# A change to a kernel

A Trainium2 kernel in Tile. Each change is traced through the code before it is run; then its result is given, and at the end why.

## The inputs

From the reference program:

~~~python
D_MODEL = 2048
BATCH = 1
SEQ = 256
DEPTH = 1
PE_DIM = 256
MIX_WIDTH = D_MODEL
ML_WIDTH = MIX_WIDTH // 2
ML_HEADS = 4
ML_DV = ML_WIDTH // ML_HEADS
ML_DQK = ML_DV // 2
ML_QK = ML_HEADS * ML_DQK
ML_CONV = 4
ML_CHUNK = 64
HG_WIDTH = MIX_WIDTH - ML_WIDTH
HG_EXPAND = 128
HG_HEADS = HG_WIDTH // HG_EXPAND
HG_DV = HG_WIDTH // HG_HEADS
HG_FDIM = HG_HEADS * HG_EXPAND
HG_CHUNK = 64
EPS = 1e-6
SPLIT_SIZES = (ML_QK, ML_QK, ML_WIDTH, ML_WIDTH, ML_WIDTH, ML_HEADS, ML_HEADS,
               HG_FDIM, HG_FDIM, HG_WIDTH, HG_WIDTH)
IN_COLS = sum(SPLIT_SIZES)
PLE_DIM = 256
CHUNK = 128
SGU_GROUPS = 8
SGU_GROUP_DIM = 128
SGU_WIDTH = SGU_GROUPS * SGU_GROUP_DIM
SB_HEADS = 8
SB_HEAD_DIM = 128
SB_WIDTH = SB_HEADS * SB_HEAD_DIM
Q_BLOCK = 128
FFN_HIDDEN = ((8 * D_MODEL + 3 * 256 - 1) // (3 * 256)) * 256
IN_COLS_2 = 2 * SGU_WIDTH + 3 * SB_WIDTH + 2 * D_MODEL
_drawn_inputs = setup_inputs
def setup_inputs(seed=0):
    out = dict(first_inputs(seed))
    for name, value in second_inputs(seed + 1).items():
        if name != "x":
            out[name + "_2"] = value
    return out
def setup_inputs(seed=0):
    import zlib
    import numpy as np
    out = dict(_drawn_inputs(seed))
    spreads = {}
    factors = {'conv_b': 8.0,
     'ml_b_i': 64.0,
     'ml_norm_w': 5.791,
     'hg_norm_w': 3.029,
     'pe_norm_w': 6.096,
     'sgu_norm_g_2': 5.029,
     'q_norm_g_2': 8.0,
     'k_norm_g_2': 8.0,
     'ple_norm_g_2': 25.233,
     'b_s_2': 2.701}
    for name, (base, spread) in spreads.items():
        noise = np.random.default_rng([zlib.crc32(name.encode()), seed]).standard_normal(out[name].shape)
        drawn = base * np.exp(spread * noise) if base else spread * noise
        out[name] = __import__('jax').numpy.asarray(drawn.astype(out[name].dtype))
    for name, factor in factors.items():
        out[name] = (out[name] * factor).astype(out[name].dtype)
    return out
~~~

## The kernel

This version passes the check below. Parts that the changes do not touch are left out, as marked.

~~~python
from contextlib import ExitStack
import numpy as np
import concourse.bacc as _bacc
import concourse.bass as bass
import concourse.tile as _tile
from concourse import mybir
from concourse.bass_utils import run_bass_kernel_spmd
F32 = mybir.dt.float32
F32R = mybir.dt.float32r
U8 = mybir.dt.uint8
AF = mybir.ActivationFunctionType
ALU = mybir.AluOpType
AX = mybir.AxisListType
D = 2048
S = 256
KD = D // 128
EPS = 1e-6
FFN = 5632
NBLK = FFN // 512
SLOT = 1036
QSCALE = 128.0 ** -0.5
CST = {}
_o = 0
for _n, _w in (
    ("norm", 16), ("fin", 16), ("attn", 16), ("pe", 16), ("ffn", 16), ("ple", 16),
    ("mln", 8), ("hgn", 8), ("cw", 32), ("cb", 8), ("lb", 16), ("qg", 1), ("kg", 1), ("sg", 8),
):
    CST[_n] = (_o, _w)
    _o += _w
NCST = _o
def emit(tc, a, stages="ABCDEFGH", dbg=None):
    nc = tc.nc
    ctx = ExitStack()
    with ctx:
        _emit(tc, nc, ctx, a, stages, dbg or (lambda name, ap: None))
def _emit(tc, nc, ctx, a, stages, dbg):
    PE, ACT, DVE, POOL = nc.tensor, nc.scalar, nc.vector, nc.gpsimd
    const = ctx.enter_context(tc.tile_pool(name="const", bufs=1))
    wraw = ctx.enter_context(tc.tile_pool(name="wraw", bufs=3))
    wsp = ctx.enter_context(tc.tile_pool(name="wsp", bufs=3))
    slots = ctx.enter_context(tc.tile_pool(name="slots", bufs=24))
    bigs = ctx.enter_context(tc.tile_pool(name="bigs", bufs=4))
    tiny = ctx.enter_context(tc.tile_pool(name="tiny", bufs=4))
    psm = ctx.enter_context(tc.tile_pool(name="psm", bufs=4, space=bass.MemoryType.PSUM))
    psa = ctx.enter_context(tc.tile_pool(name="psa", bufs=4, space=bass.MemoryType.PSUM))
    cnt = [0]
    def nm(s):
        cnt[0] += 1
        return f"{s}{cnt[0]}"
    def slot(shape, dt=F32):
        return slots.tile([128] + list(shape), dt, tag="slot", name=nm("slot"))
    def big(shape, dt=F32):
        return bigs.tile([128] + list(shape), dt, tag="big", name=nm("big"))
    def small(n, p=128, tag="t32"):
        return tiny.tile([p, n], F32, tag=tag, name=nm("tiny"))
    def mmps():
        return psm.tile([128, 512], F32, tag="mm", name=nm("mm"))
    def aux(shape=(512,), p=128):
        return psa.tile([p] + list(shape), F32, tag="aux", name=nm("aux"))
    def bc(ap, n, axis):
        ap = ap.unsqueeze(axis)
        shape = list(ap.shape)
        shape[axis] = n
        return ap.to_broadcast(shape)
    def split_chunk(raw, n, ncols, k0, first):
        hi = wsp.tile([128, n, ncols], F32R, tag="hi", name=nm("hi"))
        lo = wsp.tile([128, n, ncols], F32R, tag="lo", name=nm("lo"))
        ACT.copy(hi, raw[:, k0:k0 + n])
        DVE.tensor_tensor(lo, raw[:, k0:k0 + n], hi.bitcast(F32), op=ALU.subtract)
        return hi, lo
    def units_of(w, g, ncols, nk, fine=False):
        nu = nk // 4 if nk >= 4 else 1
        per = min(nk, 4)
        for u in (range(nu) if not isinstance(g, tuple) else g[1]):
            gi = g if not isinstance(g, tuple) else g[0]
            with tc.high_priority():
                raw = wraw.tile([128, per, ncols], F32, tag="raw", name=nm("raw"))
                src = w[gi, u].rearrange("p (k n) -> p k n", n=ncols)
                if fine and u == 0:
                    for k in range(per):
                        nc.sync.dma_start(out=raw[:, k], in_=src[:, k])
                else:
                    nc.sync.dma_start(out=raw, in_=src)
            step = 1 if (fine and u == 0) else 2
            for k0 in range(0, per, step):
                with tc.high_priority():
                    hi, lo = split_chunk(raw, step, ncols, k0, False)
                for k in range(step):
                    yield u * 4 + k0 + k, hi[:, k], lo[:, k]
    class Act:
        def __init__(self, nk):
            self.hi = [None] * (nk // 4 if nk >= 4 else 1)
            self.lo = [None] * len(self.hi)
        def get(self, k):
            return self.hi[k // 4][:, k % 4], self.lo[k // 4][:, k % 4]
        def new(self, c, n=4):
            self.hi[c] = slot([n, 256], F32R)
            self.lo[c] = slot([n, 256], F32R)
            return self.hi[c], self.lo[c]
    def group(w, g, act, nk, ncols=512, T=False, fine=False, base=0):
        ps = [mmps(), mmps()]
        us = list(g[1]) if isinstance(g, tuple) else None
        n = 0
        total = nk if us is None else len(us) * 4
        for k, wh, wl in units_of(w, g, ncols, nk, fine):
            xh, xl = act.get(k - base)
            s, e = n == 0, n == total - 1
            n += 1
            if T:
                for c in range(ncols // 128):
                    o = ps[c // 2][:, (c % 2) * 256:(c % 2) * 256 + 256]
                    cs = slice(c * 128, c * 128 + 128)
                    st = s and c % 2 == 0
                    PE.matmul(o, lhsT=wh[:, cs], rhs=xh, start=st, stop=False)
                    PE.matmul(o, lhsT=wh[:, cs], rhs=xl, start=False, stop=False)
                    PE.matmul(o, lhsT=wl[:, cs], rhs=xh, start=False, stop=e and c % 2 == 1)
            else:
                for t in range(2):
                    ts = slice(t * 128, t * 128 + 128)
                    o = ps[t][:, 0:ncols]
                    PE.matmul(o, lhsT=xh[:, ts], rhs=wh, start=s, stop=False)
                    PE.matmul(o, lhsT=xh[:, ts], rhs=wl, start=False, stop=False)
                    PE.matmul(o, lhsT=xl[:, ts], rhs=wh, start=False, stop=e)
        return ps
    act = {}
    xT = Act(16)
    cst = const.tile([128, NCST], F32, name="cst")
    nc.gpsimd.dma_start(out=cst, in_=a["cst"])
    def cc(n, i=0, w=1):
        return cst[:, CST[n][0] + i:CST[n][0] + i + w]
    def load_act(act, c, src, n, gain=None):
        raw = slot([n, 256])
        nc.sync.dma_start(out=raw, in_=src.rearrange("p (k t) -> p k t", t=256))
        hi, lo = act.new(c, n)
        if gain is None:
            ACT.copy(hi, raw)
            DVE.tensor_tensor(lo, raw, hi.bitcast(F32), op=ALU.subtract)
        else:
            for k in range(n):
                gk = cc(gain, c * 4 + k)
                ACT.activation(hi[:, k], raw[:, k], AF.Copy, scale=gk)
                DVE.scalar_tensor_tensor(lo[:, k], raw[:, k], gk, hi[:, k].bitcast(F32),
                                         op0=ALU.mult, op1=ALU.subtract)
    res = [const.tile([128, D], F32, name=f"res{t}") for t in range(2)]
    with tc.high_priority():
        load_act(xT, 0, a["xT"][0], 4, "norm")
    ones = const.tile([128, 128], F32, name="ones")
    POOL.memset(ones, 1.0)
    ident = const.tile([128, 128], F32, name="ident")
    POOL.affine_select(out=ident, in_=ones, pattern=[[-1, 128]], compare_op=ALU.is_equal,
                       fill=0.0, base=0, channel_multiplier=1)
    upper = const.tile([128, 128], F32, name="upper")
    POOL.affine_select(out=upper, in_=ones, pattern=[[1, 128]], compare_op=ALU.is_ge,
                       fill=0.0, base=0, channel_multiplier=-1)
    strict = const.tile([128, 128], F32, name="strict")
    POOL.affine_select(out=strict, in_=ones, pattern=[[1, 128]], compare_op=ALU.is_ge,
                       fill=0.0, base=-1, channel_multiplier=-1)
    nones = const.tile([128, 128], F32, name="nones")
    POOL.memset(nones, -1.0)
    nlower = const.tile([128, 128], F32, name="nlower")
    POOL.affine_select(out=nlower, in_=nones, pattern=[[-1, 128]], compare_op=ALU.is_ge,
                       fill=0.0, base=-1, channel_multiplier=1)
    nhalf = const.tile([128, 1], F32, name="nhalf")
    POOL.memset(nhalf, -0.5)
    negsel = const.tile([4, 4, 128], F32, name="negsel")
    POOL.affine_select(out=negsel, in_=bc(nones[0:4], 4, 1), pattern=[[-1, 4], [0, 128]],
                       compare_op=ALU.is_equal, fill=0.0, base=0, channel_multiplier=1)
    LV = (1, 2, 4, 8, 16, 32, 64)
    bmask = const.tile([128, len(LV), 64], U8, name="bmask")
    for i, h in enumerate(LV):
        nb = 64 // h
        m = tiny.tile([128, 64], F32, tag="m64", name=nm("m64"), bufs=2)
        m3 = m.rearrange("p (b i) -> p b i", i=h)
        POOL.affine_select(out=m3, in_=ones[:, 0:64].rearrange("p (b i) -> p b i", i=h),
                           pattern=[[-2 * h, nb], [0, h]], compare_op=ALU.is_ge,
                           fill=0.0, base=0, channel_multiplier=1)
        POOL.affine_select(out=m3, in_=m3, pattern=[[2 * h, nb], [0, h]], compare_op=ALU.is_ge,
                           fill=0.0, base=h - 1, channel_multiplier=-1)
        POOL.tensor_copy(bmask[:, i], m)
    rmask = const.tile([128, 4, 64], F32, name="rmask")
    POOL.memset(rmask, 1.0)
    POOL.memset(rmask[:, :, 0:1], 0.0)
    ifb = const.tile([128, 8], F32, name="ifb")
    nc.gpsimd.dma_start(out=ifb, in_=a["ifb"].to_broadcast([128, 8]))
    def rsqrt_mean(out, ss, n):
        ms = small(out.shape[-1])
        ms = ms[:, 0:out.shape[-1]]
        DVE.tensor_scalar(ms, ss, 1.0 / n, EPS, op0=ALU.mult, op1=ALU.add)
        POOL.tensor_tensor(out, ms, nhalf.to_broadcast(list(out.shape)), op=ALU.pow)
    def row_stats(parts):
        ss = small(2)
        DVE.tensor_reduce(ss, parts, axis=AX.X, op=ALU.add)
        r = const.tile([128, 2], F32, name=nm("rstd"))
        rsqrt_mean(r, ss, D)
        return r
    def bcast_row(r):
        dg = tiny.tile([128, 2, 128], F32, tag="dg", name=nm("dg"), bufs=1)
        for t in range(2):
            DVE.tensor_scalar(dg[:, t], ident, r[:, t:t + 1], None, op0=ALU.mult)
        p = aux()
        PE.matmul(p[:, 0:256], lhsT=ones, rhs=dg.rearrange("p a b -> p (a b)"), start=True, stop=True)
        rb = const.tile([128, 256], F32, name=nm("rb"))
        DVE.tensor_copy(rb, p[:, 0:256])
        return rb
    def new_parts():
        return const.tile([128, 2, 4], F32, name=nm("parts"))
    def square_sum(out, src):
        junk = tiny.tile([128, 512], F32, tag="junk", name=nm("junk"), bufs=2)
        ACT.activation(junk, src, AF.Square, accum_out=out)
    def transpose_split(act, c, srcs, gain=None, gi=0, n=4):
        hi, lo = act.new(c, n)
        for k0 in range(0, n, 2):
            p = aux([2, 256])
            for k in range(2):
                for t in range(2):
                    PE.transpose(p[:, k, t * 128:t * 128 + 128],
                                 srcs[t][:, (k0 + k) * 128:(k0 + k) * 128 + 128], ident)
            if gain is None:
                ACT.copy(hi[:, k0:k0 + 2], p)
                DVE.tensor_tensor(lo[:, k0:k0 + 2], p, hi[:, k0:k0 + 2].bitcast(F32), op=ALU.subtract)
            else:
                for k in range(2):
                    gk = cc(gain, gi + k0 + k)
                    ACT.activation(hi[:, k0 + k], p[:, k], AF.Copy, scale=gk)
                    DVE.scalar_tensor_tensor(lo[:, k0 + k], p[:, k], gk, hi[:, k0 + k].bitcast(F32),
                                             op0=ALU.mult, op1=ALU.subtract)
    def head_rstd(src, nh, dh):
        sq = tiny.tile([128, nh, dh], F32, tag="junk", name=nm("sq"), bufs=2)
        ACT.activation(sq, src, AF.Square)
        ss = small(nh, tag="hss")
        DVE.tensor_reduce(ss, sq, axis=AX.X, op=ALU.add)
        r = small(nh, tag="hrs")
        rsqrt_mean(r, ss, dh)
        return r
    wA, wV = a["w_a"], a["w_v"]
    ps = group(wA, 0, xT, 16, T=True, fine=True) if False else None
    first = True
    def a_rest():
        with tc.high_priority():
            for c in range(1, 4):
                load_act(xT, c, a["xT"][c], 4, "norm")
        for t in range(2):
            nc.gpsimd.dma_start(out=res[t], in_=a["x"][t * 128:t * 128 + 128, :])
    a_rest()
    pp = new_parts()
    for t in range(2):
        for n in range(4):
            square_sum(pp[:, t, n:n + 1], res[t][:, n * 512:n * 512 + 512])
    rs1 = row_stats(pp)
    rb1 = bcast_row(rs1)
    rb1b = bc(rb1, 2, 1)
    lbt = const.tile([128, 8], F32, name="lbt")
    oml = const.tile([128, 8], F32, name="oml")
    l0, l1 = cc("lb", 0, 8), cc("lb", 8, 8)
    lmx = small(8)
    DVE.tensor_tensor(lmx, l0, l1, op=ALU.max)
    le = small(16, tag="t16")
    DVE.tensor_tensor(le[:, 0:8], l0, lmx, op=ALU.subtract)
# ... lines 259 to 265 left out
    DVE.tensor_scalar(oml, lbt, -1.0, 1.0, op0=ALU.mult, op1=ALU.add)
    def evac_T(ps, dst, rb):
        for j in range(2):
            DVE.tensor_tensor(dst[:, 2 * j:2 * j + 2], ps[j].rearrange("p (a b) -> p a b", a=2), rb, op=ALU.mult)
    ft, qt = [], []
    for gi in range(2):
        ps = group(wA, gi, xT, 16, T=True, fine=(gi == 0))
        f = slot([4, 256])
        evac_T(ps, f, rb1b)
        ft.append(f)
    for gi in range(2):
        ps = group(wA, 2 + gi, xT, 16, T=True)
        f = slot([4, 256])
        evac_T(ps, f, rb1b)
        qt.append(f)
    dbg("ft0", ft[0]); dbg("qt0", qt[0])
    AT = []
    def hgrn_scores(hf):
# ... lines 284 to 297 left out
        for t in range(2):
            p = aux([4, 128])
            for h in range(4):
                ts = slice(t * 128, t * 128 + 128)
                PE.matmul(p[:, h], lhsT=kk[:, h, ts], rhs=q[:, h, ts], start=True, stop=True)
            DVE.tensor_tensor(at[:, t], p, bc(ident, 4, 1), op=ALU.mult)
        for i, hl in enumerate(LV):
            nb = 1024 // (2 * hl)
            X = slot([4, 256])
            def v(ap):
                return ap.rearrange("p a b -> p (a b)").rearrange("p (n two h) -> p n two h", two=2, h=hl)
            Xv, cv, kv, qv = v(X), v(c), v(kk), v(q)
            last = cv[:, :, 0, hl - 1:hl]
            if hl < 64:
                xf = X.rearrange("p a b -> p (a b)").rearrange("p (n w) -> p n w", w=2 * hl)
                cf = c.rearrange("p a b -> p (a b)").rearrange("p (n w) -> p n w", w=2 * hl)
                DVE.tensor_tensor(xf, cf, last.to_broadcast([128, nb, 2 * hl]), op=ALU.subtract)
                ACT.activation(Xv[:, :, 1], Xv[:, :, 1], AF.Exp)
            else:
                DVE.tensor_tensor(Xv[:, :, 0], cv[:, :, 0], last.to_broadcast([128, nb, hl]), op=ALU.subtract)
                ACT.activation(Xv[:, :, 1], cv[:, :, 1], AF.Exp)
            ACT.activation(Xv[:, :, 0], Xv[:, :, 0], AF.Exp, scale=-1.0)
# ... lines 320 to 325 left out
                    PE.matmul(p[:, t, h], lhsT=xs,
                              rhs=xs.rearrange("p (n two h) -> p n two h", two=2, h=hl)[:, :, 1],
                              start=True, stop=True)
            dst = at[:, 0:2].rearrange("p t a (n two h) -> p (t a) n two h", two=2, h=hl)[:, :, :, 1]
            DVE.copy_predicated(dst, bc(bmask[:, i].rearrange("p (n h) -> p n h", h=hl), 8, 1),
                                p.rearrange("p t a (n h) -> p (t a) n h", h=hl))
        X = slot([4, 256])
        adj = small(16, tag="adj")
        adv = adj.rearrange("p (a b) -> p a b", b=4)
        cend = c.rearrange("p a (n w) -> p a n w", w=64)[:, :, :, 63]
        DVE.tensor_tensor(adv[:, :, 0], cend[:, :, 0], cend[:, :, 1], op=ALU.add)
        DVE.tensor_copy(adv[:, :, 1], cend[:, :, 1])
        DVE.memset(adv[:, :, 2], 0.0)
        DVE.tensor_copy(adv[:, :, 3], cend[:, :, 2])
        X4 = X.rearrange("p a (n w) -> p a n w", w=64)
        c4 = c.rearrange("p a (n w) -> p a n w", w=64)
        DVE.tensor_tensor(X4[:, :, 0:2], c4[:, :, 0:2], bc(adv[:, :, 0:2], 64, 3), op=ALU.subtract)
        DVE.tensor_tensor(X4[:, :, 2:4], c4[:, :, 2:4], bc(adv[:, :, 2:4], 64, 3), op=ALU.add)
        ACT.activation(X[:, :, 0:128], X[:, :, 0:128], AF.Exp, scale=-1.0)
        ACT.activation(X[:, :, 128:256], X[:, :, 128:256], AF.Exp)
# ... lines 346 to 356 left out
    for gi in range(2):
        ps = group(wA, 4 + gi, xT, 16)
# ... lines 359 to 361 left out
    def hgrn_out(hf):
        at = AT[hf]
        for t in range(2):
            p = aux([4, 128])
            for h in range(4):
                vs = slice((4 * hf + h) * 128, (4 * hf + h) * 128 + 128)
                if t == 0:
                    PE.matmul(p[:, h], lhsT=at[:, 0, h], rhs=i_nat[0][:, vs], start=True, stop=True)
                else:
                    PE.matmul(p[:, h], lhsT=at[:, 2, h], rhs=i_nat[0][:, vs], start=True, stop=False)
                    PE.matmul(p[:, h], lhsT=at[:, 1, h], rhs=i_nat[1][:, vs], start=False, stop=True)
            y = yb[t][:, hf * 512:hf * 512 + 512].rearrange("p (a b) -> p a b", b=128)
            ACT.copy(y, p)
            r = head_rstd(y, 4, 128)
            DVE.tensor_tensor(y, y, bc(r, 128, 2), op=ALU.mult)
    for hf in range(2):
        hgrn_out(hf)
    dbg("yb0", yb[0]); dbg("yb1", yb[1])
    qk = []
    for gi in range(2):
        ps = group(wA, 6 + gi, xT, 16, T=True)
        raw = slot([4, 259])
        POOL.memset(raw[:, :, 0:3], 0.0)
        evac_T(ps, raw[:, :, 3:259], rb1b)
        acc = slot([4, 256])
        for h in range(4):
            ch = gi * 4 + h
            DVE.tensor_scalar(acc[:, h], raw[:, h, 0:256], cc("cw", ch), None, op0=ALU.mult)
            for j in range(1, 4):
                DVE.scalar_tensor_tensor(acc[:, h], raw[:, h, j:j + 256], cc("cw", 8 * j + ch), acc[:, h],
                                         op0=ALU.mult, op1=ALU.add)
        for h in range(4):
# ... lines 394 to 398 left out
    ifp = const.tile([128, 2, 8], F32, name="ifp")
    for t in range(2):
        POOL.memset(vml[t][:, :, 256:257], 1.0)
    for gi in range(3):
        ps = group(wV, gi, xT, 16, ncols=344)
# ... lines 404 to 414 left out
    def mlstm():
        fp = ifp[:, :, 4:8]
        lf = const.tile([128, 2, 4], F32, name="lf")
        t1 = const.tile([128, 2, 4], F32, name="lft")
# ... lines 419 to 423 left out
        PE.matmul(p[:, 0], lhsT=upper, rhs=lf[:, 0], start=True, stop=True)
        PE.matmul(p[:, 1], lhsT=ones, rhs=lf[:, 0], start=True, stop=False)
        PE.matmul(p[:, 1], lhsT=upper, rhs=lf[:, 1], start=False, stop=True)
        B = const.tile([128, 2, 4], F32, name="Bc")
        DVE.tensor_copy(B, p)
        cj = const.tile([128, 2, 4], F32, name="cj")
        DVE.tensor_tensor(cj, ifp[:, :, 0:4], B, op=ALU.subtract)
        p2 = aux([256], p=4)
        for t in range(2):
            PE.transpose(p2[:, t * 128:t * 128 + 128], cj[:, t], ident)
        cT = tiny.tile([4, 256], F32, tag="cT", name="cT", bufs=1)
        DVE.tensor_copy(cT, p2)
        MT = tiny.tile([4, 256], F32, tag="MT", name="MT", bufs=1)
        DVE.tensor_tensor_scan(MT, cT, cT, initial=0.0, op0=ALU.max, op1=ALU.max)
        p3 = aux([2, 4])
        for t in range(2):
            PE.transpose(p3[:, t], MT[:, t * 128:t * 128 + 128], ident[0:4, 0:4])
        em = const.tile([128, 2, 4], F32, name="em")
        DVE.tensor_tensor(em, p3, B, op=ALU.add)
        ACT.activation(em, em, AF.Exp, scale=-1.0)
        W = big([4, 384])
        for h in range(4):
            p = aux([512])
            PE.matmul(p[:, 0:256], lhsT=negsel[:, h], rhs=MT, start=True, stop=True)
            DVE.tensor_scalar(W[:, h, 0:256], p[:, 0:256], cj[:, 0, h:h + 1], 0.0, op0=ALU.add, op1=ALU.min)
            DVE.tensor_scalar(W[:, h, 256:384], p[:, 128:256], cj[:, 1, h:h + 1], 0.0, op0=ALU.add, op1=ALU.min)
# ... lines 450 to 459 left out
        for t in range(2):
            for h in range(4):
# ... lines 462 to 468 left out
                ACT.activation(dn, p[:, 256:257], AF.Abs)
                DVE.tensor_tensor(dn, dn, em[:, t, h:h + 1], op=ALU.max)
                rc = small(1, tag="rc")
                DVE.reciprocal(rc, dn)
                ACT.activation(ha[t][:, h], p[:, 0:256], AF.Copy, scale=rc)
            for h2 in range(2):
                y = ha[t][:, 2 * h2:2 * h2 + 2]
                r = head_rstd(y, 2, 256)
                DVE.tensor_tensor(y, y, bc(r, 256, 2), op=ALU.mult)
    mlstm()
    dbg("ha0", ha[0]); dbg("ha1", ha[1])
    yT = Act(16)
    for gi in range(2):
        ps = group(wA, 8 + gi, xT, 16)
        sg = slot([2, 512])
        for t in range(2):
            ACT.activation(sg[:, t], ps[t], AF.Silu, scale=rs1[:, t:t + 1])
            y = yb[t][:, gi * 512:gi * 512 + 512]
            DVE.tensor_tensor(y, y, sg[:, t], op=ALU.mult)
        transpose_split(yT, 2 + gi, [yb[t][:, gi * 512:gi * 512 + 512] for t in range(2)], "hgn", gi * 4)
    for gi in range(2):
        ps = group(wA, 10 + 2 * gi, xT, 16)
        so = slot([2, 512])
        hv = [ha[t].rearrange("p a b -> p (a b)")[:, gi * 512:gi * 512 + 512] for t in range(2)]
        for t in range(2):
            ACT.activation(so[:, t], ps[t], AF.Sigmoid, scale=rs1[:, t:t + 1])
            DVE.tensor_tensor(hv[t], hv[t], so[:, t], op=ALU.mult)
        ps = group(wA, 11 + 2 * gi, xT, 16)
        sz = slot([2, 512])
        for t in range(2):
            ACT.activation(sz[:, t], ps[t], AF.Silu, scale=rs1[:, t:t + 1])
            DVE.tensor_tensor(hv[t], hv[t], sz[:, t], op=ALU.mult)
        transpose_split(yT, gi, hv, "mln", gi * 4)
    dbg("ya0", ha[0]); dbg("yb0g", yb[0])
    if "B" not in stages:
        return
    pp = new_parts()
    hT = Act(16)
    for n in range(4):
        ps = group(a["w_out"], (n, (2, 3, 0, 1)), yT, 16)
        for t in range(2):
            r = res[t][:, n * 512:n * 512 + 512]
            DVE.tensor_tensor(r, r, ps[t], op=ALU.add)
            square_sum(pp[:, t, n:n + 1], r)
        transpose_split(hT, n, [res[t][:, n * 512:n * 512 + 512] for t in range(2)], "pe", n * 4)
    rsC = row_stats(pp)
    dbg("h1", res[0])
    if "C" not in stages:
        return
    pT = Act(2)
    load_act(pT, 0, a["pT"], 2)
    pp, pp2 = new_parts(), new_parts()
    x2T = Act(16)
    for n in range(4):
        ps = group(a["w_pe"], n, pT, 2)
        e = slot([2, 512])
        for t in range(2):
            ACT.copy(e[:, t], ps[t])
        ps = group(a["w_pg"], n, hT, 16)
        fw = tiny.tile([128, 512], F32, tag="fw", name=nm("fw"), bufs=1)
        nc.gpsimd.dma_start(out=fw, in_=a["fin"][:, n * 512:n * 512 + 512].to_broadcast([128, 512]))
        g = slot([2, 512])
        for t in range(2):
            r = res[t][:, n * 512:n * 512 + 512]
            ACT.activation(g[:, t], ps[t], AF.Sigmoid, scale=rsC[:, t:t + 1])
            DVE.tensor_tensor(g[:, t], g[:, t], e[:, t], op=ALU.mult)
            DVE.tensor_tensor(r, r, g[:, t], op=ALU.add)
            square_sum(pp[:, t, n:n + 1], r)
            DVE.tensor_tensor(r, r, fw, op=ALU.mult)
            square_sum(pp2[:, t, n:n + 1], r)
        transpose_split(x2T, n, [res[t][:, n * 512:n * 512 + 512] for t in range(2)], "attn", n * 4)
    rsF = row_stats(pp)
    ss2 = small(2)
# ... lines 542 to 544 left out
    rs2 = const.tile([128, 2], F32, name="rs2")
    rsqrt_mean(rs2, ss2, D)
    rsD = const.tile([128, 2], F32, name="rsD")
# ... lines 548 to 550 left out
    for t in range(2):
        DVE.tensor_scalar(res[t], res[t], rsF[:, t:t + 1], None, op0=ALU.mult)
    dbg("x2", res[0])
    if "D" not in stages:
        return
    wD = a["w_d"]
    qkT = {}
    for wi, (name, gain) in enumerate((("q", "qg"), ("k", "kg"))):
        gcol = cc(gain)
        if name == "q":
            gq = const.tile([128, 1], F32, name="gq")
            DVE.tensor_scalar(gq, gcol, QSCALE, None, op0=ALU.mult)
            gcol = gq
        for gi in range(2):
            ps = group(wD, 2 * wi + gi, x2T, 16)
            q = slot([2, 4, 128])
            for t in range(2):
                ACT.activation(q[:, t].rearrange("p a b -> p (a b)"), ps[t], AF.Copy, scale=rsD[:, t:t + 1])
                r = head_rstd(q[:, t], 4, 128)
                DVE.tensor_tensor(q[:, t], q[:, t], bc(r, 128, 2), op=ALU.mult)
            o = slot([4, 256])
            for h0 in (0, 2):
# ... lines 573 to 579 left out
    for gi in range(2):
        ps = group(wD, 4 + gi, x2T, 16)
# ... lines 582 to 585 left out
    def stick(b):
        q, k = qkT["q", b], qkT["k", b]
        Z, E, N = big([4, 384]), big([4, 384]), big([4, 384])
# ... lines 589 to 609 left out
        hi, lo = ybT.new(b)
        for h0 in (0, 2):
            p = aux([2, 256])
            for h in range(2):
                vs = slice((4 * b + h0 + h) * 128, (4 * b + h0 + h) * 128 + 128)
                PE.matmul(p[:, h], lhsT=vatt[0][:, vs], rhs=E[:, h0 + h, 0:256], start=True, stop=False)
                PE.matmul(p[:, h, 128:256], lhsT=vatt[1][:, vs], rhs=E[:, h0 + h, 256:384], start=False, stop=True)
            ACT.copy(hi[:, h0:h0 + 2], p)
            DVE.tensor_tensor(lo[:, h0:h0 + 2], p, hi[:, h0:h0 + 2].bitcast(F32), op=ALU.subtract)
# ... lines 619 to 621 left out
    wsT = slot([8, 128])
    nc.gpsimd.dma_start(out=wsT, in_=a["wsT"].rearrange("p (g t) -> p g t", t=128))
    DVE.tensor_tensor(wsT, wsT, bc(upper, 8, 1), op=ALU.mult)
    bsr = slot([8, 128])
    nc.gpsimd.dma_start(out=bsr.rearrange("p a b -> p (a b)"), in_=a["bs"].to_broadcast([128, 1024]))
    mixT = []
    for gi in range(2):
        ps = group(wD, 6 + gi, x2T, 16)
        v = slot([2, 4, 128])
        for t in range(2):
            ACT.activation(v[:, t].rearrange("p a b -> p (a b)"), ps[t], AF.Gelu_apprx_tanh, scale=rsD[:, t:t + 1])
            r = head_rstd(v[:, t], 4, 128)
            DVE.tensor_tensor(v[:, t], v[:, t], bc(r, 128, 2), op=ALU.mult)
        m = slot([4, 256])
        for g0 in (0, 2):
# ... lines 637 to 641 left out
            for g in range(2):
                gg = 4 * gi + g0 + g
                DVE.scalar_tensor_tensor(m[:, g0 + g].rearrange("p (c t) -> p c t", c=2),
                                         p[:, g].rearrange("p (c t) -> p c t", c=2), cc("sg", gg),
                                         bc(bsr[:, gg], 2, 1), op0=ALU.mult, op1=ALU.add)
        mixT.append(m)
    yaT = Act(8)
    for gi in range(2):
        ps = group(wD, 8 + gi, x2T, 16, T=True)
        u = slot([4, 256])
        evac_T(ps, u, rbDb)
        ACT.activation(u, u, AF.Gelu_apprx_tanh)
        DVE.tensor_tensor(u, u, mixT[gi], op=ALU.mult)
        hi, lo = yaT.new(gi)
        ACT.copy(hi, u)
        DVE.tensor_tensor(lo, u, hi.bitcast(F32), op=ALU.subtract)
    dbg("yaT", yaT.hi[0].bitcast(F32))
    if "E" not in stages:
        return
    mT = Act(16)
    for n in range(4):
        sig = []
        for j in range(2):
            ps = group(wD, 10 + 4 * j + n, x2T, 16)
            s = slot([2, 512])
            for t in range(2):
                ACT.activation(s[:, t], ps[t], AF.Sigmoid, scale=rsD[:, t:t + 1])
            sig.append(s)
        ps = group(a["w_ua"], n, yaT, 8)
        for t in range(2):
            DVE.tensor_tensor(sig[0][:, t], ps[t], sig[0][:, t], op=ALU.mult)
        ps = group(a["w_ub"], n, ybT, 8)
        for t in range(2):
            DVE.tensor_tensor(sig[1][:, t], ps[t], sig[1][:, t], op=ALU.mult)
            DVE.tensor_tensor(sig[0][:, t], sig[0][:, t], sig[1][:, t], op=ALU.add)
        transpose_split(mT, n, [sig[0][:, t] for t in range(2)])
    if "F" not in stages:
        return
    pp = new_parts()
    h3T = Act(16)
    for n in range(4):
        ps = group(a["w_o"], n, mT, 16)
        for t in range(2):
            r = res[t][:, n * 512:n * 512 + 512]
            DVE.tensor_tensor(r, r, ps[t], op=ALU.add)
            square_sum(pp[:, t, n:n + 1], r)
        transpose_split(h3T, n, [res[t][:, n * 512:n * 512 + 512] for t in range(2)], "ffn", n * 4)
    rsG = row_stats(pp)
    rbG = bcast_row(rsG)
    rbGb = bc(rbG, 2, 1)
    dbg("x3", res[0])
    if "G" not in stages:
        return
    pp = new_parts()
    h4T = Act(16)
    for lo_b, hi_b in ((0, 6), (6, NBLK)):
        hid = Act(4 * (hi_b - lo_b))
        for b in range(lo_b, hi_b):
            ps = group(a["w_fg"], b, h3T, 16, T=True)
            s = slot([4, 256])
            evac_T(ps, s, rbGb)
            ACT.activation(s, s, AF.Silu)
            DVE.tensor_tensor(s, s, bc(rbG, 4, 1), op=ALU.mult)
            ps = group(a["w_fu"], b, h3T, 16, T=True)
            for j in range(2):
                sj = s[:, 2 * j:2 * j + 2]
                DVE.tensor_tensor(sj, ps[j].rearrange("p (a b) -> p a b", a=2), sj, op=ALU.mult)
            hi, lo = hid.new(b - lo_b)
            ACT.copy(hi, s)
            DVE.tensor_tensor(lo, s, hi.bitcast(F32), op=ALU.subtract)
        last = hi_b == NBLK
        for n in range(4):
            ps = group(a["w_fo"], (n, tuple(range(lo_b, hi_b))), hid, 44, base=4 * lo_b)
            for t in range(2):
                r = res[t][:, n * 512:n * 512 + 512]
                DVE.tensor_tensor(r, r, ps[t], op=ALU.add)
                if last:
                    square_sum(pp[:, t, n:n + 1], r)
            if last:
                transpose_split(h4T, n, [res[t][:, n * 512:n * 512 + 512] for t in range(2)], "ple", n * 4)
    rsH = row_stats(pp)
    dbg("x4", res[0])
    if "H" not in stages:
        return
    p2T = Act(2)
    load_act(p2T, 0, a["p2T"], 2)
    for n in range(4):
        ps = group(a["w_pl"], n, p2T, 2)
        e = slot([2, 512])
        for t in range(2):
            ACT.copy(e[:, t], ps[t])
        ps = group(a["w_plg"], n, h4T, 16)
        g = slot([2, 512])
        for t in range(2):
            r = res[t][:, n * 512:n * 512 + 512]
            ACT.activation(g[:, t], ps[t], AF.Sigmoid, scale=rsH[:, t:t + 1])
            DVE.tensor_tensor(g[:, t], g[:, t], e[:, t], op=ALU.mult)
            DVE.tensor_tensor(g[:, t], r, g[:, t], op=ALU.add)
            nc.sync.dma_start(out=a["out"][t * 128:t * 128 + 128, n * 512:n * 512 + 512], in_=g[:, t])
def _pack(w, cols):
    k = w.shape[0]
    nk = k // 128
    per = min(nk, 4)
    out = []
    for c0, c1 in cols:
        b = w[:, c0:c1].reshape(nk // per, per, 128, c1 - c0).transpose(0, 2, 1, 3)
        out.append(b.reshape(nk // per, 128, per * (c1 - c0)))
    return np.ascontiguousarray(np.stack(out))
def _pack_t(x):
    nk = x.shape[1] // 128
    per = min(nk, 4)
    b = x.T.reshape(nk // per, per, 128, x.shape[0]).transpose(0, 2, 1, 3)
    return np.ascontiguousarray(b.reshape(nk // per, 128, per * x.shape[0]))
def _c512(starts):
    return [(s, s + 512) for s in starts]
# ... lines 757 to 767 left out
    hq, hf, hi, hg = 4104, 5128, 6152, 7176
# ... lines 769 to 790 left out
    def col(v):
        return v.reshape(-1, 128).T
# ... lines 793 to 800 left out
def build(arrays, stages="ABCDEFGH", dbg=None):
    nc = _bacc.Bacc("TRN2", target_bir_lowering=False, num_devices=1)
    a = {}
    for n, v in arrays.items():
        a[n] = nc.dram_tensor(n, v.shape, mybir.dt.from_np(v.dtype), kind="ExternalInput").ap()
    a["out"] = nc.dram_tensor("out", (S, D), F32, kind="ExternalOutput").ap()
    with _tile.TileContext(nc) as tc:
        emit(tc, a, stages, dbg(nc) if dbg else None)
    return nc
def kernel(**inputs):
    arrays = layout(inputs)
    nc = build(arrays)
    if not nc.is_finalized():
        nc.finalize()
    r = run_bass_kernel_spmd(nc, [arrays], core_ids=[0])
    return np.asarray(r.results[0]["out"]).reshape(1, S, D)
~~~

## The check

Each version is built for the chip and then run in the instruction-level simulator with its race detector on. The run must end, and the outputs must be finite and agree with the reference within bounds. A version can fail by a data race, a semaphore race, a deadlock, NaN or inf, wrong values, a read of memory that it has not written, or a refusal by the build. The simulator fills memory that was never written with NaN and refuses most reads of bytes that still belong to an earlier tile. Tile gives a tile its slot at its first write; tiles of one tag take their slots in the order in which the code first writes them, while other ready work may be reordered; a deadlock over slots is found when the kernel is built. The race detector takes semaphore waits and drains, with what follows from them, as order. Queue order serves between TensorE's matmuls and transposes, except in the row-tile case below; on another engine it does not order a compute instruction's write after an earlier compute instruction's read, whatever the distance. It also counts as data races, when nothing orders them, two engines on one PSUM bank and 32-partition quadrant, reads included; two matmuls from different row tiles of one tiling mode into one bank and quadrant; and two Pool instructions in which different Q7 cores both read or both write the same 16 partitions, the cores being counted from each operand's start partition. A wait on an engine's compute instruction covers its earlier compute instructions. Most reads of SBUF or PSUM bytes last written under another tensor's name are refused, padding included.

## Change 1, to the kernel above

~~~diff
--- before.py
+++ after.py
@@ -38,7 +38,8 @@
     const = ctx.enter_context(tc.tile_pool(name="const", bufs=1))
     wraw = ctx.enter_context(tc.tile_pool(name="wraw", bufs=3))
     wsp = ctx.enter_context(tc.tile_pool(name="wsp", bufs=3))
-    slots = ctx.enter_context(tc.tile_pool(name="slots", bufs=24))
+    slots = ctx.enter_context(tc.tile_pool(name="slots", bufs=22))
+    tmps = ctx.enter_context(tc.tile_pool(name="tmps", bufs=3))
     bigs = ctx.enter_context(tc.tile_pool(name="bigs", bufs=4))
     tiny = ctx.enter_context(tc.tile_pool(name="tiny", bufs=4))
     psm = ctx.enter_context(tc.tile_pool(name="psm", bufs=4, space=bass.MemoryType.PSUM))
@@ -49,6 +50,8 @@
         return f"{s}{cnt[0]}"
     def slot(shape, dt=F32):
         return slots.tile([128] + list(shape), dt, tag="slot", name=nm("slot"))
+    def tmp(shape, dt=F32):
+        return tmps.tile([128] + list(shape), dt, tag="tmp", name=nm("tmp"))
     def big(shape, dt=F32):
         return bigs.tile([128] + list(shape), dt, tag="big", name=nm("big"))
     def small(n, p=128, tag="t32"):
@@ -68,7 +71,7 @@
         ACT.copy(hi, raw[:, k0:k0 + n])
         DVE.tensor_tensor(lo, raw[:, k0:k0 + n], hi.bitcast(F32), op=ALU.subtract)
         return hi, lo
-    def units_of(w, g, ncols, nk, fine=False):
+    def units_of(w, g, ncols, nk, fine=False, hook=None):
         nu = nk // 4 if nk >= 4 else 1
         per = min(nk, 4)
         for u in (range(nu) if not isinstance(g, tuple) else g[1]):
@@ -81,6 +84,8 @@
                         nc.sync.dma_start(out=raw[:, k], in_=src[:, k])
                 else:
                     nc.sync.dma_start(out=raw, in_=src)
+            if hook is not None:
+                hook(u + 1)
             step = 1 if (fine and u == 0) else 2
             for k0 in range(0, per, step):
                 with tc.high_priority():
@@ -89,7 +94,7 @@
                     yield u * 4 + k0 + k, hi[:, k], lo[:, k]
     class Act:
         def __init__(self, nk):
-            self.hi = [None] * (nk // 4 if nk >= 4 else 1)
+            self.hi = [None] * max(nk // 4, 1)
             self.lo = [None] * len(self.hi)
         def get(self, k):
             return self.hi[k // 4][:, k % 4], self.lo[k // 4][:, k % 4]
@@ -97,12 +102,12 @@
             self.hi[c] = slot([n, 256], F32R)
             self.lo[c] = slot([n, 256], F32R)
             return self.hi[c], self.lo[c]
-    def group(w, g, act, nk, ncols=512, T=False, fine=False, base=0):
+    def group(w, g, act, nk, ncols=512, T=False, fine=False, base=0, hook=None):
         ps = [mmps(), mmps()]
         us = list(g[1]) if isinstance(g, tuple) else None
         n = 0
         total = nk if us is None else len(us) * 4
-        for k, wh, wl in units_of(w, g, ncols, nk, fine):
+        for k, wh, wl in units_of(w, g, ncols, nk, fine, hook):
             xh, xl = act.get(k - base)
             s, e = n == 0, n == total - 1
             n += 1
@@ -129,7 +134,7 @@
     def cc(n, i=0, w=1):
         return cst[:, CST[n][0] + i:CST[n][0] + i + w]
     def load_act(act, c, src, n, gain=None):
-        raw = slot([n, 256])
+        raw = tmp([n, 256])
         nc.sync.dma_start(out=raw, in_=src.rearrange("p (k t) -> p k t", t=256))
         hi, lo = act.new(c, n)
         if gain is None:
@@ -162,9 +167,6 @@
                        fill=0.0, base=-1, channel_multiplier=1)
     nhalf = const.tile([128, 1], F32, name="nhalf")
     POOL.memset(nhalf, -0.5)
-    negsel = const.tile([4, 4, 128], F32, name="negsel")
-    POOL.affine_select(out=negsel, in_=bc(nones[0:4], 4, 1), pattern=[[-1, 4], [0, 128]],
-                       compare_op=ALU.is_equal, fill=0.0, base=0, channel_multiplier=1)
     LV = (1, 2, 4, 8, 16, 32, 64)
     bmask = const.tile([128, len(LV), 64], U8, name="bmask")
     for i, h in enumerate(LV):
@@ -199,7 +201,7 @@
             DVE.tensor_scalar(dg[:, t], ident, r[:, t:t + 1], None, op0=ALU.mult)
         p = aux()
         PE.matmul(p[:, 0:256], lhsT=ones, rhs=dg.rearrange("p a b -> p (a b)"), start=True, stop=True)
-        rb = const.tile([128, 256], F32, name=nm("rb"))
+        rb = tiny.tile([128, 256], F32, tag="rb", name=nm("rb"), bufs=1)
         DVE.tensor_copy(rb, p[:, 0:256])
         return rb
     def new_parts():
@@ -233,14 +235,14 @@
         rsqrt_mean(r, ss, dh)
         return r
     wA, wV = a["w_a"], a["w_v"]
-    ps = group(wA, 0, xT, 16, T=True, fine=True) if False else None
-    first = True
     def a_rest():
-        with tc.high_priority():
-            for c in range(1, 4):
+        for t in range(2):
+            nc.sync.dma_start(out=res[t], in_=a["x"][t * 128:t * 128 + 128, :])
+    def load_x_chunk(c):
+        if c < 4:
+            with tc.high_priority():
                 load_act(xT, c, a["xT"][c], 4, "norm")
-        for t in range(2):
-            nc.gpsimd.dma_start(out=res[t], in_=a["x"][t * 128:t * 128 + 128, :])
+    ps0 = group(wA, 0, xT, 16, T=True, fine=True, hook=load_x_chunk)
     a_rest()
     pp = new_parts()
     for t in range(2):
@@ -269,7 +271,7 @@
             DVE.tensor_tensor(dst[:, 2 * j:2 * j + 2], ps[j].rearrange("p (a b) -> p a b", a=2), rb, op=ALU.mult)
     ft, qt = [], []
     for gi in range(2):
-        ps = group(wA, gi, xT, 16, T=True, fine=(gi == 0))
+        ps = ps0 if gi == 0 else group(wA, gi, xT, 16, T=True)
         f = slot([4, 256])
         evac_T(ps, f, rb1b)
         ft.append(f)
@@ -303,7 +305,7 @@
             DVE.tensor_tensor(at[:, t], p, bc(ident, 4, 1), op=ALU.mult)
         for i, hl in enumerate(LV):
             nb = 1024 // (2 * hl)
-            X = slot([4, 256])
+            X = tmp([4, 256])
             def v(ap):
                 return ap.rearrange("p a b -> p (a b)").rearrange("p (n two h) -> p n two h", two=2, h=hl)
             Xv, cv, kv, qv = v(X), v(c), v(kk), v(q)
@@ -329,7 +331,7 @@
             dst = at[:, 0:2].rearrange("p t a (n two h) -> p (t a) n two h", two=2, h=hl)[:, :, :, 1]
             DVE.copy_predicated(dst, bc(bmask[:, i].rearrange("p (n h) -> p n h", h=hl), 8, 1),
                                 p.rearrange("p t a (n h) -> p (t a) n h", h=hl))
-        X = slot([4, 256])
+        X = tmp([4, 256])
         adj = small(16, tag="adj")
         adv = adj.rearrange("p (a b) -> p a b", b=4)
         cend = c.rearrange("p a (n w) -> p a n w", w=64)[:, :, :, 63]
@@ -380,7 +382,7 @@
     qk = []
     for gi in range(2):
         ps = group(wA, 6 + gi, xT, 16, T=True)
-        raw = slot([4, 259])
+        raw = tmp([4, 259])
         POOL.memset(raw[:, :, 0:3], 0.0)
         evac_T(ps, raw[:, :, 3:259], rb1b)
         acc = slot([4, 256])
@@ -428,12 +430,15 @@
         DVE.tensor_copy(B, p)
         cj = const.tile([128, 2, 4], F32, name="cj")
         DVE.tensor_tensor(cj, ifp[:, :, 0:4], B, op=ALU.subtract)
+        negsel = tmp([4, 128])[0:4]
+        POOL.affine_select(out=negsel, in_=bc(nones[0:4], 4, 1), pattern=[[-1, 4], [0, 128]],
+                           compare_op=ALU.is_equal, fill=0.0, base=0, channel_multiplier=1)
         p2 = aux([256], p=4)
         for t in range(2):
             PE.transpose(p2[:, t * 128:t * 128 + 128], cj[:, t], ident)
-        cT = tiny.tile([4, 256], F32, tag="cT", name="cT", bufs=1)
+        cM = tmp([2, 256])
+        cT, MT = cM[0:4, 0], cM[0:4, 1]
         DVE.tensor_copy(cT, p2)
-        MT = tiny.tile([4, 256], F32, tag="MT", name="MT", bufs=1)
         DVE.tensor_tensor_scan(MT, cT, cT, initial=0.0, op0=ALU.max, op1=ALU.max)
         p3 = aux([2, 4])
         for t in range(2):
@@ -480,7 +485,7 @@
     yT = Act(16)
     for gi in range(2):
         ps = group(wA, 8 + gi, xT, 16)
-        sg = slot([2, 512])
+        sg = tmp([2, 512])
         for t in range(2):
             ACT.activation(sg[:, t], ps[t], AF.Silu, scale=rs1[:, t:t + 1])
             y = yb[t][:, gi * 512:gi * 512 + 512]
@@ -488,13 +493,13 @@
         transpose_split(yT, 2 + gi, [yb[t][:, gi * 512:gi * 512 + 512] for t in range(2)], "hgn", gi * 4)
     for gi in range(2):
         ps = group(wA, 10 + 2 * gi, xT, 16)
-        so = slot([2, 512])
+        so = tmp([2, 512])
         hv = [ha[t].rearrange("p a b -> p (a b)")[:, gi * 512:gi * 512 + 512] for t in range(2)]
         for t in range(2):
             ACT.activation(so[:, t], ps[t], AF.Sigmoid, scale=rs1[:, t:t + 1])
             DVE.tensor_tensor(hv[t], hv[t], so[:, t], op=ALU.mult)
         ps = group(wA, 11 + 2 * gi, xT, 16)
-        sz = slot([2, 512])
+        sz = tmp([2, 512])
         for t in range(2):
             ACT.activation(sz[:, t], ps[t], AF.Silu, scale=rs1[:, t:t + 1])
             DVE.tensor_tensor(hv[t], hv[t], sz[:, t], op=ALU.mult)
@@ -502,6 +507,8 @@
     dbg("ya0", ha[0]); dbg("yb0g", yb[0])
     if "B" not in stages:
         return
+    pT = Act(2)
+    load_act(pT, 0, a["pT"], 2)
     pp = new_parts()
     hT = Act(16)
     for n in range(4):
@@ -515,19 +522,17 @@
     dbg("h1", res[0])
     if "C" not in stages:
         return
-    pT = Act(2)
-    load_act(pT, 0, a["pT"], 2)
     pp, pp2 = new_parts(), new_parts()
     x2T = Act(16)
     for n in range(4):
         ps = group(a["w_pe"], n, pT, 2)
-        e = slot([2, 512])
+        e = tmp([2, 512])
         for t in range(2):
             ACT.copy(e[:, t], ps[t])
         ps = group(a["w_pg"], n, hT, 16)
-        fw = tiny.tile([128, 512], F32, tag="fw", name=nm("fw"), bufs=1)
+        fw = tmp([512])
         nc.gpsimd.dma_start(out=fw, in_=a["fin"][:, n * 512:n * 512 + 512].to_broadcast([128, 512]))
-        g = slot([2, 512])
+        g = tmp([2, 512])
         for t in range(2):
             r = res[t][:, n * 512:n * 512 + 512]
             ACT.activation(g[:, t], ps[t], AF.Sigmoid, scale=rsC[:, t:t + 1])
@@ -563,7 +568,7 @@
             gcol = gq
         for gi in range(2):
             ps = group(wD, 2 * wi + gi, x2T, 16)
-            q = slot([2, 4, 128])
+            q = tmp([2, 4, 128])
             for t in range(2):
                 ACT.activation(q[:, t].rearrange("p a b -> p (a b)"), ps[t], AF.Copy, scale=rsD[:, t:t + 1])
                 r = head_rstd(q[:, t], 4, 128)
@@ -627,7 +632,7 @@
     mixT = []
     for gi in range(2):
         ps = group(wD, 6 + gi, x2T, 16)
-        v = slot([2, 4, 128])
+        v = tmp([2, 4, 128])
         for t in range(2):
             ACT.activation(v[:, t].rearrange("p a b -> p (a b)"), ps[t], AF.Gelu_apprx_tanh, scale=rsD[:, t:t + 1])
             r = head_rstd(v[:, t], 4, 128)
@@ -648,7 +653,7 @@
     yaT = Act(8)
     for gi in range(2):
         ps = group(wD, 8 + gi, x2T, 16, T=True)
-        u = slot([4, 256])
+        u = tmp([4, 256])
         evac_T(ps, u, rbDb)
         ACT.activation(u, u, AF.Gelu_apprx_tanh)
         DVE.tensor_tensor(u, u, mixT[gi], op=ALU.mult)
@@ -663,7 +668,7 @@
         sig = []
         for j in range(2):
             ps = group(wD, 10 + 4 * j + n, x2T, 16)
-            s = slot([2, 512])
+            s = tmp([2, 512])
             for t in range(2):
                 ACT.activation(s[:, t], ps[t], AF.Sigmoid, scale=rsD[:, t:t + 1])
             sig.append(s)
@@ -698,7 +703,7 @@
         hid = Act(4 * (hi_b - lo_b))
         for b in range(lo_b, hi_b):
             ps = group(a["w_fg"], b, h3T, 16, T=True)
-            s = slot([4, 256])
+            s = tmp([4, 256])
             evac_T(ps, s, rbGb)
             ACT.activation(s, s, AF.Silu)
             DVE.tensor_tensor(s, s, bc(rbG, 4, 1), op=ALU.mult)
@@ -710,6 +715,9 @@
             ACT.copy(hi, s)
             DVE.tensor_tensor(lo, s, hi.bitcast(F32), op=ALU.subtract)
         last = hi_b == NBLK
+        if last:
+            p2T = Act(2)
+            load_act(p2T, 0, a["p2T"], 2)
         for n in range(4):
             ps = group(a["w_fo"], (n, tuple(range(lo_b, hi_b))), hid, 44, base=4 * lo_b)
             for t in range(2):
@@ -723,15 +731,13 @@
     dbg("x4", res[0])
     if "H" not in stages:
         return
-    p2T = Act(2)
-    load_act(p2T, 0, a["p2T"], 2)
     for n in range(4):
         ps = group(a["w_pl"], n, p2T, 2)
-        e = slot([2, 512])
+        e = tmp([2, 512])
         for t in range(2):
             ACT.copy(e[:, t], ps[t])
         ps = group(a["w_plg"], n, h4T, 16)
-        g = slot([2, 512])
+        g = tmp([2, 512])
         for t in range(2):
             r = res[t][:, n * 512:n * 512 + 512]
             ACT.activation(g[:, t], ps[t], AF.Sigmoid, scale=rsH[:, t:t + 1])
~~~

### Trace

1. The hunks, in order.
- Pools: `slots` goes from 24 to 22 bufs; new pool `tmps` has bufs=3, one tag "tmp".
- `tmp()` helper added.
- `units_of` and `group` gain `hook`, called as `hook(u + 1)` after each raw weight DMA.
- `Act.__init__`: `max(nk // 4, 1)`, the same value.
- `load_act`: `raw` becomes a tmp.
- `negsel` leaves `const`.
- `bcast_row`: `rb` moves to `tiny`, tag "rb", bufs=1.
- `res` loads move to `nc.sync`; `ps0 = group(wA, 0, ...)` is emitted before `a_rest()` and the row statistics, with xT chunks 1 to 3 loaded by the hook.
- First evacuation uses `ps0`.
- `X` (twice) and conv `raw` become tmp.
- `mlstm`: `negsel` and `cM` (holding `cT`, `MT`) become tmp.
- `sg`, `so`, `sz` become tmp.
- `pT` load moves before the w_out loop.
- `e`, `fw`, `g`, `q`, `v`, `u`, `s` become tmp.
- `p2T` load moves before the last w_fo loop; stage H `e`, `g` become tmp.

2. Does the hook fill `xT` before `act.get`? At u=0 `hook(1)` loads chunk 1 and k=0..3 read chunk 0, loaded earlier by `load_act(xT, 0, ...)`. At u=1 `hook(2)` runs, k=4..7 read chunk 1. At u=3 `hook(4)` fails `c < 4` and k=12..15 read chunk 3, loaded at u=2. Every chunk exists one unit ahead. Each tmp `raw` is released after its ACT and DVE readers.

3. Does the early `ps0` block PSUM? It holds 2 of the 4 "mm" slots until `evac_T(ps, f, rb1b)`. `rb1` needs `res`, `square_sum`, `row_stats` and an `aux()` tile from `psa`, a different pool. The gi=1 group takes the other two mm slots; later groups wait on the evacuation, which needs nothing from them. No cycle arises. The `res` DMAs are fp32 to fp32 with no cast, legal on the sync queue.

4. SBUF, per partition. The constant `SLOT = 1036` equals the conv raw `[4, 259]`: 4144 B, padded to 4160. The tile `at` is indexed `at[:, 2, h]`, so it is larger than a slot or lives in `bigs`; its allocation is left out. Before: 24 × 4160 = 99840 B. After: tmps 3 × 4160 = 12480; slots 22 × at most 4160 = 91520; sum at most 104000, a growth of 4160. Removed: `negsel` 2048, `cT` 1024, `MT` 1024, `fw` 2048, three const `rb` tiles 3072 replaced by one of 1024. Savings are 8192 B, so the total falls.

5. Is one `rb` slot enough? `rb1` is last read in the `qk` loop, `evac_T(ps, raw[:, :, 3:259], rb1b)`, unless left-out lines read it later in stage A. `rbDb` is made in lines 548 to 550 (left out) after stage C, and last read at `evac_T(ps, u, rbDb)`. `rbG` is written after `rsG`. Each lifetime ends in program order before the next first write, so the slot is handed on without a cycle.

6. Tmp liveness against 3 slots.
- `hgrn_scores`: one `X` per level, successive.
- `mlstm`: `negsel` and `cM`, two live. `negsel` is written by `affine_select` on partitions 0 to 3 across `[4, 128]`; the matmul reads `negsel[:, h]`, the same partitions. `cT` is written by `DVE.tensor_copy(cT, p2)`, `MT` by the scan from `cT`; both start at partition 0, and reads stay in `cM[0:4]`. Nothing unwritten is read. The Pool input `nones[0:4]` and output both start at partition 0.
- Stage C: `e`, `fw`, `g` fill all three. The next `e` waits for the old `e`, released after `DVE.tensor_tensor(g[:, t], g[:, t], e[:, t])`, earlier in program order. The next `fw` DMA waits for a release, also earlier.
- Stage E: two `s` live, `sig[0]` until `transpose_split`; the next n takes the third slot and then that of `sig[1]`.
- Stage H: `e` and `g`; `g` is held until its output DMA completes.
None exceeds three.

7. Slot count in the FFN, first pass (`lo_b, hi_b = 0, 6`). `h3T = Act(16)` holds 4 × 2 = 8 slots and is read again in the second pass, so it stays live throughout. `hid` holds 6 × 2 = 12 until the w_fo groups read it. Total 20, with `s` now in tmp: 20 ≤ 22. `mT` is last read in the w_o loop before this.

8. Second pass (6, 11). During the b loop: `h3T` 8 plus `hid` 5 × 2 = 10 gives 18. `h3T` is last read by `group(a["w_fu"], 10, ...)`. Then `p2T` takes 2, and `h4T` grows by 2 per n: 10 + 2 + 8 = 20 at n=3. That fits in 22.

9. Stage B and C. In the w_out loop: `yT` 8, `pT` 2, `hT` up to 8 gives 18; `xT` was last read at group 13, `yb` and `ha` by the transposes before. Stage C: `hT` 8, `pT` 2, `x2T` 8 gives 18.

10. Stage E. `x2T` 8, `yaT` 4, `ybT` 4, `mT` growing to 8. At n=3: `mT` chunks 0 to 2 hold 6, so 22 are live while the n=3 groups run. Does `mT.new(3)` need 24? Its first write, in `transpose_split(mT, 3, ...)`, comes after `group(wD, 10 + 4 * j + 3, x2T, 16)`, the last reader of `x2T`, and after the last `w_ua`, `w_ub` groups. Those tiles are released first. At n=2: 16 + 4 = 20 before, 22 after `mT.new(2)`. The peak is exactly 22. In the passing code it was 22 plus two `s` slots = 24, which agrees with bufs=24. `mixT`, `wsT`, `bsr` are dead by then: `mixT[gi]` is last read before `yaT.new(gi)`. The count closes with no margin.

11. Stage D. Live: `x2T` 8, `qkT` 4 tiles `o`, `vatt` (allocation left out; indexed up to 1024 columns, two tiles), `ybT` 4: 18 at most. Later `x2T` 8, `ybT` 4, `wsT`, `bsr`, `mixT` 2, `yaT` 4: 20 at most. If the calls to `stick` in lines 619 to 621 precede this, the two sets do not add; those lines are left out.

12. Stage A. `xT` 8, `ft` 2, `qt` 2 and the two `acc` tiles of `qk`; `c`, `kk`, `at`, `i_nat`, `yb`, `ha`, `vml` are allocated in left-out lines. At the gate loops: `xT` 8, `yT` up to 8, `yb` 2, `ha` 2 if slots. `yT` chunks 2, 3 finish with `yb` still held, at 8 + 4 + 2 + 2 = 16; then `yb` is released, and it is at most 20 overall. The peak inside `hgrn_scores` and `mlstm` cannot be formed; the temporaries `X`, conv `raw`, `sg`, `so`, `sz` left the pool there, lowering demand by one or two.

13. Tile inserts the waits for each tmp reuse, including the Pool `memset(raw[:, :, 0:3], 0.0)` and the SWDGE write of `fw`, which fills all 512 columns that `DVE.tensor_tensor(r, r, fw)` reads.

14. Weighing. No printed line yields a read of unwritten bytes, a race or a space overflow. The riskiest point is slot pressure: stage E peaks at exactly 22, closed by `x2T` being last read in the n=3 `wD` groups before `transpose_split(mT, 3, ...)` writes; stage C uses exactly 3 tmps. A slot deadlock in the left-out part of stage A remains possible but is not shown. The forecast is a pass.

Verdict before the run: it passes the check (chance of passing: 66 in 100).

### Result

The version passed the check.

## Why change 1 passed

A near version was refused by the build:

~~~text
ValueError: Not enough space for pool "tiny" with 10.625 kb per partition, max_allocated=0 in MemoryType.SB. There was 8.03125 kb per partition left
  Pool allocated at kernel.py:44
  line 818, in kernel: nc = build(arrays)
  line 814, in build: emit(tc, a, stages, dbg(nc) if dbg else None)
  line 34, in emit: with ctx:
~~~

From that version to this one:

~~~diff
--- before.py
+++ after.py
@@ -168,7 +168,4 @@
     nhalf = const.tile([128, 1], F32, name="nhalf")
     POOL.memset(nhalf, -0.5)
-    negsel = const.tile([4, 4, 128], F32, name="negsel")
-    POOL.affine_select(out=negsel, in_=bc(nones[0:4], 4, 1), pattern=[[-1, 4], [0, 128]],
-                       compare_op=ALU.is_equal, fill=0.0, base=0, channel_multiplier=1)
     LV = (1, 2, 4, 8, 16, 32, 64)
     bmask = const.tile([128, len(LV), 64], U8, name="bmask")
@@ -205,5 +202,5 @@
         p = aux()
         PE.matmul(p[:, 0:256], lhsT=ones, rhs=dg.rearrange("p a b -> p (a b)"), start=True, stop=True)
-        rb = const.tile([128, 256], F32, name=nm("rb"))
+        rb = tiny.tile([128, 256], F32, tag="rb", name=nm("rb"), bufs=1)
         DVE.tensor_copy(rb, p[:, 0:256])
         return rb
@@ -434,10 +431,13 @@
         cj = const.tile([128, 2, 4], F32, name="cj")
         DVE.tensor_tensor(cj, ifp[:, :, 0:4], B, op=ALU.subtract)
+        negsel = tmp([4, 128])[0:4]
+        POOL.affine_select(out=negsel, in_=bc(nones[0:4], 4, 1), pattern=[[-1, 4], [0, 128]],
+                           compare_op=ALU.is_equal, fill=0.0, base=0, channel_multiplier=1)
         p2 = aux([256], p=4)
         for t in range(2):
             PE.transpose(p2[:, t * 128:t * 128 + 128], cj[:, t], ident)
-        cT = tiny.tile([4, 256], F32, tag="cT", name="cT", bufs=1)
+        cM = tmp([2, 256])
+        cT, MT = cM[0:4, 0], cM[0:4, 1]
         DVE.tensor_copy(cT, p2)
-        MT = tiny.tile([4, 256], F32, tag="MT", name="MT", bufs=1)
         DVE.tensor_tensor_scan(MT, cT, cT, initial=0.0, op0=ALU.max, op1=ALU.max)
         p3 = aux([2, 4])
@@ -531,5 +531,5 @@
             ACT.copy(e[:, t], ps[t])
         ps = group(a["w_pg"], n, hT, 16)
-        fw = tiny.tile([128, 512], F32, tag="fw", name=nm("fw"), bufs=1)
+        fw = tmp([512])
         nc.gpsimd.dma_start(out=fw, in_=a["fin"][:, n * 512:n * 512 + 512].to_broadcast([128, 512]))
         g = tmp([2, 512])
~~~

SBUF space is what refused the near version. The message states the rule: a pool must fit in what earlier pools leave per partition. The near version's `tiny` needed 10.625 KiB with 8.03125 left, 2656 B short.

The original kernel held the same `negsel`, `rb`, `cT`, `MT` and `fw`, but with 24 slot-sized buffers. With `slots` at 22 and `tmps` at 3 there are 25, up to 4160 B more.

The four hunks repay this. `const` loses `negsel` (2048 B) and the `rb` tiles (3072 B, if `rbDb` comes from `bcast_row`; that line is left out). `tiny` loses `cT`, `MT` (1024 each) and `fw` (2048), and gains one `rb` (1024), so it needs 7.625 KiB. About 13.03 KiB is left, so about 5.4 KiB is spare (computed, not printed). `tmps` does not grow: a tag is sized to its largest tile, `tmp([4, 259])`, and the three newcomers take 2048 B each.

The reuse stays sound. `fw = tmp([512])` makes three live tmps with `e` and `g`, equal to `bufs=3`. With `tag="rb", bufs=1`, the last printed read of `rb1`, `evac_T(ps, raw[:, :, 3:259], rb1b)`, precedes the next `rb` write. The chip was not run.

The trace in hindsight. Step 4 decided it: growth of at most 4160 B against savings of 2048 + 1024 + 1024 + 2048 + 3072 − 1024 = 8192 B. Step 14 ranked slot pressure as the riskiest point; the near version shows that space was a live limit too, by 2656 B. Steps 4 and 5 (third `rb`, `rbDb`), 11 (`vatt`, `stick`) and 12 (stage A peak) rested on left-out lines; the placement of `at` in step 4 was a guess. The pass settles the doubt left in steps 12 and 14: 22 slots and 3 tmps build without a slot deadlock, and one `rb` slot suffices.

To carry over. When a change splits a pool or adds one in a kernel near the SBUF limit, add up bufs × largest tile per tag before and after, counting each small fixed tile moved into a shared tag. Then count that tag's live tiles against its bufs at the busiest loop.
